# A change to a kernel

A Trainium2 kernel in raw Bass. Each change is traced through the code before it is run; then its result is given, and at the end why.

## The inputs

From the reference program:

~~~python
D_MODEL = 2048
BATCH = 1
SEQ = 256
DEPTH = 1
N_META = 16
RWKV_HEAD = 64
RWKV_HEADS = D_MODEL // RWKV_HEAD
RWKV_DIM = RWKV_HEADS * RWKV_HEAD
DECAY_LORA = 96
ICL_LORA = 96
GATE_LORA = 256
DECAY_SCALE = math.exp(-0.5)
GN_EPS = 64e-5
POOL_WINDOWS = (2, 4, 8, 16)
POOL_GROUPS = len(POOL_WINDOWS)
POOL_DIM = D_MODEL // 2
POOL_GROUP_DIM = POOL_DIM // POOL_GROUPS
N_BRANCHES = 2
RWKV_SPLITS = (RWKV_DIM, RWKV_DIM, RWKV_DIM, DECAY_LORA, ICL_LORA, GATE_LORA)
RWKV_COLS = sum(RWKV_SPLITS)
IN_COLS = RWKV_COLS + POOL_DIM + N_BRANCHES * D_MODEL
PEER_HEADS = 8
PEER_TOPK = 16
N_KEYS = 128
N_EXPERTS = N_KEYS * N_KEYS
PEER_KEY_DIM = 256
PEER_HALF = PEER_KEY_DIM // 2
PEER_BLOCK = 128
DN_ALPHA = (2.0 * DEPTH) ** 0.25
DN_BETA = (8.0 * DEPTH) ** -0.25
LN_EPS = 1e-5
kernel_name = 'hybrid_rwkv7_pool_peer_deepnorm'
_drawn_inputs = setup_inputs
def setup_inputs(seed: int = 0) -> dict:
    key = jax.random.key(seed)
    ks = iter(jax.random.split(key, 40))
    nrm = lambda shape, scale: jax.random.normal(next(ks), shape, jnp.float32) * scale
    uni = lambda shape, lo, hi: jax.random.uniform(next(ks), shape, jnp.float32, lo, hi)
    L, D = DEPTH, D_MODEL
    return {
        'x': nrm((BATCH, SEQ, D), 1.0),
        'meta_tokens': nrm((N_META, D), 1.0),
        'ln_in_g': 1.0 + nrm((D,), 0.05),
        'ln_in_b': nrm((D,), 0.05),
        'w_in': nrm((L, D, IN_COLS), D ** -0.5),
        'mu_shift': uni((L, RWKV_COLS), 0.0, 1.0),
        'w0': uni((L, RWKV_DIM), -4.0, 2.0),
        'w_w2': nrm((L, DECAY_LORA, RWKV_DIM), DECAY_LORA ** -0.5),
        'a0': nrm((L, RWKV_DIM), 0.5),
        'w_a2': nrm((L, ICL_LORA, RWKV_DIM), ICL_LORA ** -0.5),
        'w_g2': nrm((L, GATE_LORA, RWKV_DIM), GATE_LORA ** -0.5),
        'k_k': 0.85 + nrm((L, RWKV_DIM), 0.05),
        'k_a': 1.0 + nrm((L, RWKV_DIM), 0.05),
        'r_k': nrm((L, RWKV_HEADS, RWKV_HEAD), 0.1),
        'gn_g': 1.0 + nrm((L, RWKV_DIM), 0.05),
        'gn_b': nrm((L, RWKV_DIM), 0.05),
        'w_pool': nrm((L, POOL_GROUPS, POOL_GROUP_DIM, POOL_GROUP_DIM), POOL_GROUP_DIM ** -0.5),
        'pool_scale': 1.0 + nrm((L, POOL_DIM), 0.1),
        'b_gate': nrm((L, N_BRANCHES, D), 0.1),
        'w_branch_a': nrm((L, RWKV_DIM, D), RWKV_DIM ** -0.5),
        'w_branch_b': nrm((L, POOL_DIM, D), POOL_DIM ** -0.5),
        'w_out': nrm((L, D, D), DN_BETA * D ** -0.5),
        'ln1_g': 1.0 + nrm((L, D), 0.05),
        'ln1_b': nrm((L, D), 0.05),
        'w_q_peer': nrm((L, D, PEER_HEADS * PEER_KEY_DIM), D ** -0.5),
        'sub_keys': nrm((L, 2, N_KEYS, PEER_HALF), PEER_HALF ** -0.5),
        'u_table': nrm((L, N_EXPERTS, D), D ** -0.5),
        'v_table': nrm((L, N_EXPERTS, D), DN_BETA),
        'ln2_g': 1.0 + nrm((L, D), 0.05),
        'ln2_b': nrm((L, D), 0.05),
    }
def setup_inputs(seed=0):
    import zlib
    import numpy as np
    out = dict(_drawn_inputs(seed))
    spreads = {}
    factors = {}
    for name, (base, spread) in spreads.items():
        noise = np.random.default_rng([zlib.crc32(name.encode()), seed]).standard_normal(out[name].shape)
        drawn = base * np.exp(spread * noise) if base else spread * noise
        out[name] = __import__('jax').numpy.asarray(drawn.astype(out[name].dtype))
    for name, factor in factors.items():
        out[name] = (out[name] * factor).astype(out[name].dtype)
    return out
~~~

## The kernel

This version passes the check below. Parts that the changes do not touch are left out, as marked.

~~~python
import concourse.bass as bass
from concourse import mybir
from contextlib import ExitStack
import numpy as np
F32 = mybir.dt.float32
I32 = mybir.dt.int32
U32 = mybir.dt.uint32
F32R = mybir.dt.float32r
ALU = mybir.AluOpType
ACT = mybir.ActivationFunctionType
AX = mybir.AxisListType
P = 128
D = 2048
KT = D // P
META = 16
SEQ = 256
T = META + SEQ
TT = SEQ // P
# ... lines 19 to 21 left out
NCH = 5
# ... lines 23 to 34 left out
HEADS = 8
TOPK = 16
# ... lines 37 to 39 left out
C_ID, C_IOTA, NKEPT = 0, 128, 144
# ... lines 41 to 44 left out
HALF = CH // 2
ROW_ALIGN = 512
def constants():
    both = np.zeros((P, NKEPT + NCONST), np.float32)
    kept, c = both[:, :NKEPT], both[:, NKEPT:]
# ... lines 50 to 71 left out
class Core:
    def __init__(self, nc, ctx):
        self.nc, self.ctx, self.sems = nc, ctx, []
    def sem(self, name, kept=False):
        s = self.nc.alloc_semaphore(name)
        if not kept:
            self.sems.append(s)
        return s
# ... lines 80 to 82 left out
    def sb(self, name, shape, dt=F32, ctx=None, side="left", align=32):
        return (ctx or self.ctx).enter_context(self.nc.sbuf_tensor(name, shape, dt, side=side, align_bytes=align))
    def ps(self, name, shape, ctx):
        return ctx.enter_context(self.nc.psum_tensor(name, shape, F32))
    def open_weights(self, w, ctx):
        half = [P, KT // 2, P]
        self.w_raw, self.w_high, self.w_rest = ([self.sb(f"{n}{i}", half, ctx=ctx) for i in range(3)] for n in ("w_half", "w_half_high", "w_half_rest"))
        self.s_raw = [self.sem(f"w_half{i}", kept=True) for i in range(3)]
        self.s_rounded, self.s_split, self.s_used = (self.sem(n, kept=True) for n in ("w_half_rounded", "w_half_split", "w_half_used"))
        W, A, B = (x.rearrange("(k p) c -> p k c", p=P) for x in (w["w_in"][0], w["w_branch_a"][0], w["w_branch_b"][0]))
# ... lines 93 to 98 left out
    def open_routing(self):
# ... lines 100 to 106 left out
        self.sc, self.sc2 = self.sb("scores", [P, TT, 2, N_KEYS]), self.sb("scores_left", [P, 2, N_KEYS])
        self.sv, self.si, self.sif = self.sb("side_best", [P, 2, TOPK]), self.sb("side_index", [P, 2, TOPK], U32), self.sb("side_index_f", [P, 2, TOPK])
        self.cand, self.cand2 = self.sb("candidates", [P, TOPK, TOPK]), self.sb("candidates_left", [P, TOPK * TOPK])
        self.tv, self.ti = self.sb("top", [P, TOPK]), self.sb("top_pos", [P, TOPK], U32)
        self.pij, self.pf = self.sb("top_side_pos", [P, 2, TOPK], U32), self.sb("top_side_pos_f", [P, 2, TOPK])
        self.hot = self.sb("one_hot", [P, 2, TOPK, TOPK])
        self.ef, self.ex = self.sb("expert_sides", [P, 2, TOPK]), self.sb("expert_f", [P, TOPK])
        self.s_s, self.s_scored, self.s_shift, self.s_exp, self.s_idx = (self.sem(f"route_{n}") for n in ("scores", "scored", "shift", "exp", "idx"))
# ... lines 115 to 120 stand in the diff
    def query_part(self, h, i, kt):
        return self.query_w[h % 3][2 * kt // KT][:, kt % (KT // 2), i * P:(i + 1) * P]
    def load_half(self, sp, g):
        src, h, c0 = self.halves[g]
        wait(sp, self.s_split, g - 2)
        sp.dma_start(self.w_raw[g % 3][:], src[:, h * KT // 2:(h + 1) * KT // 2, c0:c0 + P]).then_inc(self.s_raw[g % 3], 16)
    def round_half(self, act, g):
        wait(act, self.s_used, g - 2)
        act.wait_ge(self.s_raw[g % 3], 16 * (g // 3) + 16)
        self.nc.scalar.copy(self.w_high[g % 3][:].bitcast(F32R), self.w_raw[g % 3][:]).then_inc(self.s_rounded, 1)
    def rest_half(self, dve, g):
        dve.wait_ge(self.s_rounded, g + 1)
        rest_bits(self.nc.vector, self.w_rest[g % 3][:], self.w_raw[g % 3][:], self.w_high[g % 3][:]).then_inc(self.s_split, 1)
def wait(eng, sem, value):
    if not isinstance(value, int) or value > 0:
        eng.wait_ge(sem, value)
def leading_bits(nc, high, x):
    return nc.vector.tensor_copy(high.bitcast(F32R), x)
def rest_bits(eng, low, x, high):
    return eng.tensor_tensor(low.bitcast(F32R), x, high, ALU.subtract)
def split(nc, high, low, x):
# ... lines 142 to 144 left out
def product(nc, out, wts, x, start, stop):
    (wh, wl), (xh, xl) = wts, x
    for n, (a, b) in enumerate(((wh, xh), (wh, xl), (wl, xh))):
        mm = nc.tensor.matmul(out, a.bitcast(F32R), b.bitcast(F32R), start=start and n == 0, stop=stop and n == 2)
    return mm
def front_stage(k, w):
    nc = k.nc
    with ExitStack() as ctx:
        sb = lambda name, shape: k.sb(name, shape, ctx=ctx)
        lraw, lhigh, lrest = (sb(f"lora_weights{n}", [P, KT, POOL0 - LORA0]) for n in ("", "_high", "_rest"))
        turned = [sb(f"x_turned{i}", [P, KT, P]) for i in range(TT)]
        meta_turned = sb("meta_turned", [P, KT, META])
        raw, gb_raw, gb = sb("raw_vectors", [P, 2, P]), sb("ln_in_rows", [2 * KT, P]), sb("ln_in_vectors", [P, 2 * KT])
# ... lines 158 to 160 left out
        tp = [*k.project, k.ps("turn", [P, 512], ctx)]
        pv = k.ps("turn_vectors", [P, 512], ctx)
        pp = [k.ps(f"lora_project{i}", [P, T], ctx) for i in range(4)]
        s_meta, s_x = k.sem("in_meta"), [k.sem("in_x0"), k.sem("in_x1")]
        s_id, s_gb_raw, s_gb_turn, s_gb = k.sem("in_identity"), k.sem("in_ln_rows"), k.sem("in_ln_turned"), k.sem("in_ln_vectors")
        s_const, s_zero, s_raw, s_pv, s_om = (k.sem(f"in_{n}") for n in ("const", "zero", "raw", "vectors_turned", "one_minus_mu"))
        s_var, s_rstd, s_h = k.sem("in_var"), k.sem("in_rstd"), k.sem("in_h")
        s_turn, s_meta_ev, s_ev, s_hT = k.sem("in_turned"), k.sem("in_meta_evacuated"), k.sem("in_evacuated"), k.sem("in_hT")
        s_w, s_wround, s_wsplit = [k.sem(f"lora_w{g}") for g in range(4)], k.sem("lora_rounded"), k.sem("lora_split")
        s_mm, s_own, s_mix, s_wide = k.sem("lora_projected"), k.sem("lora_own"), k.sem("lora_mixed"), k.sem("in_gamma_beta")
        ident = k.kept[:, C_ID:C_ID + P]
# ... lines 172 to 174 left out
        QK, HK = KT // 4, KT // 2
        block = ctx.enter_context(nc.Block())
        @block.sync
        def _(sp):
            for t in range(TT):
                sp.dma_start(k.h[:, t, :], w["x"][0, t * P:(t + 1) * P, :]).then_inc(s_x[t], 16)
            src = w["w_in"][0].rearrange("(k p) c -> p k c", p=P)
            for g in range(4):
                sp.dma_start(lraw[:, QK * g:QK * g + QK, :], src[:, QK * g:QK * g + QK, LORA0:POOL0]).then_inc(s_w[g], 16)
            for g in range(3):
                k.load_half(sp, g)
            sp.dma_start(k.const[:], w["consts"][:, NKEPT:NKEPT + NCONST]).then_inc(s_const, 16)
            for n, (dst, g) in enumerate(((gam, "ln_in_g"), (bet, "ln_in_b"))):
                sp.wait_ge(s_hT, 2 + PIECES.index((n, 3)))
                sp.dma_start(dst, row_broadcast(w[g])).then_inc(s_wide, 16)
            for g in range(3, 6):
                k.load_half(sp, g)
            sp.wait_ge(s_const, 16)
        @block.gpsimd
        def _(pool):
            mu = w["mu_shift"][0, 0:3 * D].rearrange("(r c) -> r c", c=P)
            nc.gpsimd.memset(raw[:], 0.0).then_inc(s_zero, 1)
# ... lines 197 to 203 left out
            for r in rows:
                done = 0
                while done < r.shape[0]:
                    n = min(r.shape[0] - done, P - at % P)
                    pool.dma_start(raw[at % P:at % P + n, at // P, :], r[done:done + n, :]).then_inc(s_raw, 16)
# ... lines 209 to 213 left out
        def _(pe):
            pe.wait_ge(s_id, 16)
            pe.wait_ge(s_gb_raw, 32)
            nc.tensor.transpose(pv[:, 256:256 + 2 * KT], gb_raw[:], ident[0:2 * KT, 0:2 * KT]).then_inc(s_gb_turn, 1)
# ... lines 218 to 221 left out
            def turn(n):
# ... lines 223 to 226 left out
                if n > 2:
                    pe.wait_ge(s_ev, n - 2)
# ... lines 229 to 236 left out
            nc.tensor.transpose(pv[:, P:2 * P], raw[:, 1, :], ident).then_inc(s_pv, 1)
            def project(i, g):
# ... lines 239 to 243 left out
            def quarter_ready(g):
                pe.wait_ge(s_hT, 1 + TT * (g + 1))
# ... lines 246 to 253 left out
            for i in ORDER4:
# ... lines 255 to 258 left out
                mm.then_inc(s_mm, 1)
            for kt in range(KT):
                g, kh = divmod(kt, HK)
                if kh == 0:
                    pe.wait_ge(k.s_split, g + 1)
                mm = product(nc, k.project[0][:, 0:T], (k.w_high[g][:, kh, :], k.w_rest[g][:, kh, :]),
                             (k.hT_high[:, kt, :], k.hT[:, kt, :]), kt == 0, kt == KT - 1)
                if kh == HK - 1:
                    mm.then_inc(k.s_used, 1)
        @block.scalar
        def _(act):
            act.dma_start(xm, w["meta_tokens"]).then_inc(s_meta, 16)
            act.dma_start(k.kept[:], w["consts"][:, 0:NKEPT]).then_inc(s_id, 16)
# ... lines 272 to 279 left out
            nc.scalar.copy(gb[:], pv[:, 256:256 + 2 * KT]).then_inc(s_gb, 1)
            def round_lora(g):
                act.wait_ge(s_w[g], 16)
                nc.scalar.copy(lhigh[:, QK * g:QK * g + QK, :].bitcast(F32R), lraw[:, QK * g:QK * g + QK, :]).then_inc(s_wround, 1)
# ... lines 284 to 286 left out
            for n, (t, q) in enumerate(PIECES):
# ... lines 288 to 292 left out
                for j in range(4):
                    kt = 4 * q + j
                    ins = nc.scalar.activation(turned[t][:, kt, :], tp[(n + 1) % 3][:, j * P:(j + 1) * P], ACT.Identity,
# ... lines 296 to 319 left out
        def _(dve):
# ... lines 321 to 335 left out
            def rounded(n):
# ... lines 337 to 394 left out
            def residual(g, op, t):
                v.tensor_tensor(k.h[:, t, :], k.h[:, t, :], g, op)
# ... lines 397 to 448 left out
def rwkv_stage(k, w):
    nc = k.nc
    with ExitStack() as ctx:
        sb = lambda name, shape: k.sb(name, shape, ctx=ctx)
        two = lambda name, shape: [sb(f"{name}{i}", shape) for i in range(2)]
        three = lambda name, shape: [sb(f"{name}{i}", shape) for i in range(3)]
        HK = KT // 2
# ... lines 456 to 524 left out
        def _(pe):
            at, lead = [KT], [KT]
            def f(n, b, par):
                for _ in range(n):
# ... lines 529 to 531 left out
                    tile, kt = divmod(at[0], KT)
                    g, kh = divmod(at[0], HK)
# ... lines 534 to 744 left out
        def _(dve):
# ... lines 746 to 819 left out
            def Z(i, p, par):
                if i == 0:
# ... lines 822 to 826 left out
                    n.tensor_tensor(yb[:], yb[:], block_mask(C_M1 + HALF, NCH), ALU.add).then_inc(q["Y"], 1)
# ... lines 828 to 842 left out
            def T_(i, p, par):
                wait(dve, q["WT"], p * 5 + i)
                c0 = chunks(i).start
                if i in CARRIED:
                    both = inv[1][:, 0:TP].rearrange("p (c b t) -> p b c t", b=2, t=HALF)
                    n.tensor_tensor(yz[:], yz[:], both, ALU.add).then_inc(q["Y"], 1)
# ... lines 849 to 853 left out
                add = c3(inv[1][:, c0 * HALF:NCH * HALF], HALF)
                if i == LEVELS - 1:
                    wait(dve, q["Yfull"], p + 1)
                    y = ys[par][:, c0:, HALF:CH]
                    n.tensor_tensor(y, y, add, ALU.add).then_inc(q["Y"], 1)
                    return
                n.tensor_tensor(yb[:, c0:], yb[:, c0:], add, ALU.add).then_inc(q["Y"], 1)
# ... lines 861 to 866 left out
            def s_(c, p, par):
                if c < NCH - 1:
# ... lines 869 to 871 left out
                    if c:
                        ins = n.scalar_tensor_tensor(out=new, in0=s_ps, scalar=end, in1=spc[:], op0=ALU.mult, op1=ALU.add)
                    else:
                        ins = n.tensor_scalar(new, s_ps, end, None, ALU.mult)
                    ins.then_inc(q["S"], 1)
# ... lines 877 to 894 left out
            def gy(_, p, par):
# ... lines 896 to 898 left out
                rest_bits(n, k.ya_rest[:, p, :], yc[:], k.ya_high[:, p, :]).then_inc(q["done"], 1)
# ... lines 900 to 923 left out
def quarter(c):
    return slice(c * 512, (c + 1) * 512)
def row_broadcast(v):
    return v.rearrange("(a d) -> a d", a=1).to_broadcast((P, D))
def merge_stage(k, w):
    nc = k.nc
    groups = len(POOL_WINDOWS)
    with ExitStack() as ctx:
        HK = KT // 2
        parts = [(n, h) for n, kts in enumerate((KT, KT, KT, KT // 2)) for h in range(kts // HK)]
        PARTS = len(parts)
        gt = [k.sb(f"merge_gates{i}", [P, 2, SEQ], ctx=ctx) for i in range(2)]
        ps = [[k.project[n] if (i, n) in ((0, 0), (0, 1)) else k.ps(f"merge_ps{i}{n}", [P, 512], ctx) for n in range(4)] for i in range(2)]
        wm = k.pool_mix
        earlier = list(k.sems)
        s_wm, s_mix, s_window = [k.sem(f"pool_wm{g}") for g in range(groups)], k.sem("pool_mixed"), k.sem("pool_window")
        sums = [k.const[:, i * T:(i + 1) * T] for i in range(2)]
# ... lines 941 to 946 stand in the diff
            return ps[1][m // 2][:, m % 2 * SEQ:m % 2 * SEQ + SEQ]
        @block.sync
        def _(sp):
            for g in range(groups):
                sp.dma_start(wm[:, g, :, :], w["w_pool"][0, g].rearrange("(j p) d -> p j d", p=P)).then_inc(s_wm[g], 16)
            for g in range(first + GATES + 3, last):
# ... lines 953 to 959 stand in the diff
                hs = [j for j, (o, _) in enumerate(parts) if o == n]
                for j in hs:
                    g = first + m * PARTS + j
                    pe.wait_ge(k.s_split, g + 1)
                    for kh in range(HK):
                        kt = parts[j][1] * HK + kh
                        mm = product(nc, ps[m % 2][n][:, 0:SEQ], [x[g % 3][:, kh, :] for x in (k.w_high, k.w_rest)],
# ... lines 967 to 969 left out
                    mm.then_inc(k.s_used, 1)
# ... lines 971 to 981 left out
            for m in range(KT):
                wait(pe, s_done, m - 1)
                if m == 1:
                    pe.wait_ge(s_yb, 2 * groups)
                if m:
                    tile(m, 0, h)
                    tile(m, 1, h)
                tile(m, 2, (k.ya_high, k.ya_rest), None if m else mix)
# ... lines 990 to 995 stand in the diff
                for j, (n, h) in enumerate(parts):
                    g = first + m * PARTS + j
                    if first + GATES + 2 <= g + 3 < last:
                        k.round_half(act, g + 3)
                    if j == 0 and m:
                        act.wait_ge(s_sum, m)
                        nc.scalar.copy(k.mT_high[:, m - 1, :].bitcast(F32R), gt[(m - 1) % 2][:, 0, :]).then_inc(s_high, 1)
                    if n < 2 and h == 1:
                        wait(act, s_done, m - 1)
# ... lines 1005 to 1010 stand in the diff
                            nc.scalar.activation(k.ybT_high[:, y, :].bitcast(F32R), mixed(y), ACT.Copy,
                                                 scale=k.pool_scale[:, y:y + 1]).then_inc(s_yb_high, 1)
            act.wait_ge(s_sum, KT)
            nc.scalar.copy(k.mT_high[:, KT - 1, :].bitcast(F32R), gt[(KT - 1) % 2][:, 0, :]).then_inc(s_high, 1)
        @block.vector
        def _(dve):
            v = nc.vector
# ... lines 1018 to 1023 stand in the diff
                    g = first + m * PARTS + j
                    if first + GATES + 1 <= g + 3 < last:
                        k.rest_half(dve, g + 3)
                    if j == 0 and m:
                        keep(m - 1)
                    if m == 0 and j == 3:
                        for y in range(2 * groups):
# ... lines 1031 to 1040 stand in the diff
                        v.drain()
                        v.tensor_tensor(gt[m % 2][:, 0, :], gt[m % 2][:, 0, :], gt[m % 2][:, 1, :], ALU.add).then_inc(s_sum, 1)
            keep(KT - 1)
def residual(k, x, ps):
    return k.nc.vector.scalar_tensor_tensor(out=x, in0=x, scalar=ALPHA, in1=ps, op0=ALU.mult, op1=ALU.add)
def exps(k, act, h, t):
    act.wait_ge(k.s_shift, 2 * h + t + 1)
    k.nc.scalar.activation(k.gates[:, t, h, :], k.gates[:, t, h, :], ACT.Exp).then_inc(k.s_exp, 1)
# ... lines 1049 to 1062 left out
def route(k, dve, h, t):
# ... lines 1064 to 1074 left out
    v.tensor_tensor(k.gates[:, t, h, :], tv[:], tv[:, 0:1].to_broadcast((P, TOPK)), ALU.subtract).then_inc(k.s_shift, 1)
# ... lines 1076 to 1086 left out
    v.scalar_tensor_tensor(out=ex[:], in0=ef[:, 0], scalar=float(N_KEYS), in1=ef[:, 1], op0=ALU.mult, op1=ALU.add)
    d()
    v.tensor_copy(k.idx[:, t, h, :], ex[:]).then_inc(k.s_idx, 1)
def out_stage(k, w):
    nc = k.nc
    NB, QK = D // 512, KT // 4
# ... lines 1093 to 1102 stand in the diff
        s_pair_turn, s_pair, s_side_mm, s_side = (k.sem(n) for n in ("mean_std_turn", "mean_std", "side_mm", "side"))
        vec_raw, pair = k.cand2[0:2 * KT, 0:P], k.tv[:, 0:2]
# ... lines 1105 to 1121 stand in the diff
                        sp.dma_start(vec_raw[i * KT:(i + 1) * KT, :], w[name][0].rearrange("(r c) -> r c", c=P)).then_inc(s_key_in, 16)
                if g in (4, 5):
                    k.load_query(sp, w, 0, g - 4)
                if g in (7, 8):
                    dst, src = ((k.gam, "ln1_g"), (k.bet, "ln1_b"))[g - 7]
                    sp.dma_start(dst[:], row_broadcast(w[src][0])).then_inc(k.s_gb, 16)
                if g in (11, 13):
                    k.load_query(sp, w, 2, g // 2 - 5)
            for i in range(2):
                sp.wait_ge(s_split, QUARTERS - 1 + i)
                k.load_query(sp, w, 1, i)
        @block.tensor
# ... lines 1134 to 1140 stand in the diff
                    mm = part(n, q4, t, kh)
                return mm
            def turn(c):
                pe.wait_ge(s_ev, TT * c + 1)
                if c == 1:
# ... lines 1146 to 1151 left out
            def query(c):
                if c == 0:
                    pe.wait_ge(k.s_query_w[0], 32)
                for kt in range(4 * c, 4 * c + 4):
                    pe.wait_ge(s_tc, kt + 1)
                    for i in range(2):
# ... lines 1158 to 1168 stand in the diff
                for t in range(TT):
                    if q4 == 0 and n > 1:
                        pe.wait_ge(s_ev, TT * (n - 2) + t + 1)
                    mm = whole(n, q4, t)
                    if q4 == 3 and t == 0:
                        mm.then_inc(s_mm, 1)
                if q4 < 3:
                    mm.then_inc(s_used, 1)
# ... lines 1177 to 1182 stand in the diff
                    nc.tensor.transpose(tp[0][:, 2 * P:2 * P + 2 * KT], vec_raw, ident[0:2 * KT, 0:2 * KT]).then_inc(s_key_turn, 1)
                if n and q4 == 1:
                    turn(n - 1)
                if n and q4 == 3:
                    query(n - 1)
            last = NB - 1
            for q4 in range(4):
                pe.wait_ge(s_split, 4 * last + q4 + 1)
                if q4 == 0:
                    pe.wait_ge(s_ev, TT * (last - 2) + 1)
                mm = whole(last, q4, 0)
                if q4 == 1:
                    turn(last - 1)
            mm.then_inc(s_mm, 1)
            query(last - 1)
            turn(last)
            pe.wait_ge(s_ev, TT * (last - 2) + 2)
# ... lines 1200 to 1206 stand in the diff
                mm = nc.tensor.matmul(tp[0][0:2, i * P:(i + 1) * P], k.qT[i][:, GB], k.kT[:, i, :], start=True, stop=True)
            mm.then_inc(s_side_mm, 1)
            part(last, 0, 1, 2)
            pe.wait_ge(s_ev, TT * (last - 1) + 1)
            pe.wait_ge(s_pair, 1)
# ... lines 1212 to 1217 left out
            for q4 in range(1, 4):
                mm = whole(last, q4, 1)
            mm.then_inc(s_mm, 1)
        @block.scalar
        def _(act):
            def rounded(g):
                if g >= 4:
# ... lines 1225 to 1245 stand in the diff
                if g == 8:
                    act.wait_ge(s_key_turn, 1)
                    nc.scalar.copy(k.kT[:], tp[0][:, 0:2 * P].rearrange("p (s c) -> p s c", s=2)).then_inc(s_key, 1)
                    nc.scalar.copy(k.h1T[:, :, GB], tp[0][:, 2 * P:2 * P + 2 * KT].rearrange("p (c k) -> p k c", c=2)).then_inc(s_key, 1)
# ... lines 1250 to 1256 left out
            for i in range(2):
                nc.scalar.copy(k.qT[i][:, 0:P + 2], raw_query[i][:, 0:P + 2]).then_inc(s_q, 1)
            act.wait_ge(s_side_mm, 1)
            nc.scalar.copy(side, tp[0][0:2, 0:2 * P].rearrange("p (s c) -> p s c", s=2)).then_inc(s_side, 1)
            act.wait_ge(s_smm, 1)
            for i in range(2):
                ins = nc.scalar.activation(k.sc[:, 0, i, :], score[i], ACT.Copy, scale=k.rs[:, 0, 2:3])
            ins.then_inc(k.s_s, 1)
            exps(k, act, 0, 0)
        @block.vector
# ... lines 1267 to 1277 stand in the diff
                nc.vector.drain()
                nc.vector.bn_stats(k.stats[:, 0, NB - 1, :], x(NB - 1))
                norm_variance(nc, k.stats[:, 0], k.mv[:, 0], k.rs[:, 0]).then_inc(s_var, 1)
                nc.vector.tensor_scalar(pair[:, 0:1], k.mv[:, 0, 0:1], -1.0, None, ALU.mult)
                dve.wait_ge(s_rt, 1)
                norm_refine(nc, k.rs[:, 0])
                nc.vector.tensor_tensor(pair[:, 1:2], k.rs[:, 0, 0:1], k.rs[:, 0, 2:3], ALU.mult).then_inc(s_rstd, 1)
                dve.wait_ge(k.s_gb, 32)
# ... lines 1286 to 1300 stand in the diff
                    evacuate(n, t)
                nc.vector.drain()
                for t in range(TT):
                    nc.vector.bn_stats(k.stats[:, t, n, :], k.h[:, t, quarter(n)])
                for g in range(4 * n + 7, min(4 * n + 11, QUARTERS)):
# ... lines 1306 to 1308 left out
def route_peer_stage(k, w, out):
    nc = k.nc
    RU, RV, RD, UNIT = 6, 5, 8, 4
    AHEAD = 3
    TAIL = UNIT
    SLOTS = TT * HEADS * TOPK
    UNITS = SLOTS // UNIT
    PER_HEAD = TOPK // UNIT
    PER_TILE = UNITS // TT
    CLOSER = PER_TILE + 8
# ... lines 1319 to 1326 stand in the diff
        gam, bet, stats, mv, rs = k.gam, k.bet, k.stats, k.mv, k.rs
        y, rows = (k.third[:, i * KT // 2:(i + 1) * KT // 2, :].rearrange("p k c -> p (k c)") for i in range(2))
        pick = sb("row_of_two", [2, 2, P])
        acc0, late = k.bank[0:4], k.bank[4:8]
        acc, pq, pk = (acc0, late), late[0:2], late[2:4]
        s_tp, s_tc, s_h, s_h0 = k.sem("peer_turn"), k.sem("peer_turned"), k.sem("ln1_second"), k.sem("ln1_first")
        s_qmm, s_q, s_smm, s_s = k.sem("route_q_mm"), k.sem("route_q"), k.sem("route_s_mm"), k.s_s
        s_scored, s_idx, s_exp, s_gate = k.s_scored, k.s_idx, k.s_exp, k.sem("route_gate")
        s_var1, s_rt1 = k.sem("ln1_second_var"), k.sem("ln1_second_root")
        s_u = [k.sem(f"up_arrived{i}") for i in range(RU)]
        s_v = [k.sem(f"down_arrived{i}") for i in range(RV)]
        s_dot, s_gelu, s_weight, s_diag, s_added = k.sem("peer_dot"), k.sem("peer_gelu"), k.sem("peer_weight"), k.sem("peer_diag"), k.sem("peer_added")
        s_tail = k.sem("peer_tail")
        s_pick, s_row, s_wide = k.sem("row_pick"), k.sem("ln2_row"), k.sem("ln2_wide")
        WIDE_MM, WIDE_COPY = (PER_TILE - 8, PER_TILE - 4), (PER_TILE - 4, PER_TILE)
        s_aid, s_gb, s_var, s_root, s_norm, s_out = k.sem("peer_aid"), k.sem("ln2_rows"), k.sem("peer_var"), k.sem("peer_root"), k.sem("peer_norm"), k.sem("peer_out")
        ident = k.kept[:, C_ID:C_ID + P]
# ... lines 1344 to 1347 left out
        def last(t, c):
# ... lines 1349 to 1355 left out
        def _(sp):
            for h in range(3, HEADS):
                sp.wait_ge(s_qmm, 2 * (h - 3) + 2)
                for i in range(2):
                    k.load_query(sp, w, h, i)
            sp.wait_ge(s_qmm, 2 * max(range(2, HEADS, 3)) + 2)
            for i, n in enumerate(("ln2_g", "ln2_b")):
                sp.dma_start(rows[i:i + 1, :], w[n]).then_inc(s_gb, 16)
            for t in range(TT):
                for i, c in enumerate(WRITE[t]):
                    sp.wait_ge(s_norm, 4 * t + i + 1)
                    sp.dma_start(out[0, t * P:(t + 1) * P, quarter(c)], y[:, quarter(c)]).then_inc(s_out, 16)
            sp.wait_ge(s_out, 16 * 4 * TT)
        @block.gpsimd
        def _(pool):
            for u in range(UNITS + 1):
                for i in range(UNIT):
                    if u < UNITS:
                        n = UNIT * u + i
                        t, h, j = place(n)
                        if j == 0:
# ... lines 1377 to 1389 stand in the diff
            def query(h, part, parts):
                for m in range(2 * KT * part // parts, 2 * KT * (part + 1) // parts):
                    i, kt = divmod(m, KT)
                    if kt == 0:
                        pe.wait_ge(k.s_query_w[h % 3], 32 * (h // 3) + 32)
                        pe.wait_ge(s_q, 2 * h - 1 + i)
                    mm = nc.tensor.matmul(pq[i][:, 0:SEQ], k.query_part(h, i, kt), k.h1T[:, kt, :], start=(kt == 0), stop=(kt == KT - 1))
                    if kt == KT - 1:
                        mm.then_inc(s_qmm, 1)
            def score(h, where=range(TT)):
# ... lines 1400 to 1409 left out
            def second_head(t):
                for i in range(2):
# ... lines 1412 to 1414 left out
                    for kt in range(KT):
                        if i == 0 and t == 0 and kt % 4 == 0:
                            pe.wait_ge(s_tc, kt // 4 + 1)
# ... lines 1418 to 1421 left out
            def widen(i):
                if i == 0:
                    pe.wait_ge(s_gb, 32)
                    pe.wait_ge(s_pick, 2)
                    pe.wait_ge(s_q, 2 * HEADS)
                    pe.wait_ge(s_s, 2 * HEADS)
                else:
                    pe.wait_ge(s_wide, 4)
                for c in range(4):
                    nc.tensor.matmul(late[c][:], pick[:, i, :], rows[0:2, quarter(c)], start=True, stop=True).then_inc(s_row, 1)
# ... lines 1432 to 1458 left out
            for u in range(UNITS):
# ... lines 1460 to 1463 left out
                for i in range(UNIT):
                    n = UNIT * u + i
                    t = n // (HEADS * TOPK)
                    pe.wait_ge(s_v[n % RV], 16 * (n // RV) + 16)
# ... lines 1468 to 1488 left out
        def _(act):
            def query(h):
                for i in range(2):
                    act.wait_ge(s_qmm, 2 * h + i + 1)
                    act.wait_ge(s_smm, h)
                    nc.scalar.copy(k.qT[i][:], pq[i][:, 0:SEQ]).then_inc(s_q, 1)
            def scores(h, t):
# ... lines 1496 to 1498 left out
                for i in range(2):
                    ins = nc.scalar.copy(k.sc[:, t, i, :], pk[i][:, t * P:(t + 1) * P])
                ins.then_inc(s_s, 1)
# ... lines 1502 to 1506 left out
            def second_tile():
                turned(1)
                for i in range(2):
                    act.wait_ge(s_qmm, i + 1)
                    nc.scalar.copy(k.qT[i][:, P:SEQ], pq[i][:, P:SEQ]).then_inc(s_q, 1)
# ... lines 1512 to 1514 left out
            def diagonal(u):
                act.wait_ge(s_weight, u + 1)
                for n in range(UNIT * u, UNIT * (u + 1)):
                    if n >= RD:
                        act.wait_ge(s_added, n - RD + 1)
                    nc.scalar.activation(dg[n % RD][:], ident, ACT.Copy, scale=weights[:, n:n + 1]).then_inc(s_diag, 1)
# ... lines 1521 to 1525 left out
            for u in range(UNITS):
# ... lines 1527 to 1544 left out
                if u in WIDE_COPY:
                    i = WIDE_COPY.index(u)
                    for c in range(4):
                        act.wait_ge(s_row, 4 * i + c + 1)
                        nc.scalar.copy((gam, bet)[i][:, quarter(c)], late[c][:]).then_inc(s_wide, 1)
# ... lines 1550 to 1556 left out
        def _(dve):
            v, d = nc.vector, nc.vector.drain
            v.tensor_scalar(aid[:], ident, ALPHA, None, ALU.mult).then_inc(s_aid, 1)
            for i in range(2):
                v.tensor_copy(pick[:, i, :], ident[0:2, i:i + 1].to_broadcast((2, P))).then_inc(s_pick, 1)
            def gate(h, t):
                dve.wait_ge(s_exp, 2 * h + t + 1)
                v.tensor_reduce(gsum[:], k.gates[:, t, h, :], AX.X, ALU.add)
                d()
                v.reciprocal(grec[:], gsum[:])
                d()
# ... lines 1568 to 1574 stand in the diff
                dve.wait_ge(s_gelu, u + 1)
                dve.wait_ge(s_gate, 2 * h + t + 1)
                v.tensor_tensor(weights[:, UNIT * u:UNIT * (u + 1)], dots[:, UNIT * u:UNIT * (u + 1)], k.gates[:, t, h, j:j + UNIT],
                                ALU.mult).then_inc(s_weight, 1)
            def second_norm(c):
                x = lambda c: k.h[:, 1, quarter(c)]
                norm_scale(nc, x(c), rs[:, 1], bet[:, quarter(c)]).then_inc(s_h, 1)
# ... lines 1582 to 1584 left out
            def finish(part):
                if part == 0:
                    dve.wait_ge(s_added, HEADS * TOPK)
# ... lines 1588 to 1602 left out
                for c in own:
                    norm_scale(nc, y[:, quarter(c)], rs[:, 0], bet[:, quarter(c)]).then_inc(s_norm, 1)
            def tail():
# ... lines 1606 to 1609 left out
                for n in range(SLOTS - TAIL, SLOTS):
                    d()
                    dve.wait_ge(s_v[n % RV], 16 * (n // RV) + 16)
# ... lines 1613 to 1626 left out
                for c in WRITE[1]:
                    norm_scale(nc, y[:, quarter(c)], rs[:, 1], bet[:, quarter(c)]).then_inc(s_norm, 1)
# ... lines 1629 to 1631 left out
            for c in range(2, 4):
                norm_scale(nc, k.h[:, 0, quarter(c)], rs[:, 0], bet[:, quarter(c)]).then_inc(s_h0, 1)
# ... lines 1634 to 1667 left out
def program(nc, w, out):
    ctx = ExitStack()
    with ctx:
        k = Core(nc, ctx)
        k.lora_tiles = ((LORA0, DECAY_LORA), (LORA0 + DECAY_LORA, ICL_LORA),
                        (POOL0 - GATE_LORA, P), (POOL0 - P, P))
        k.kept = k.sb("constants_kept", [P, NKEPT])
# ... lines 1675 to 1680 stand in the diff
            k.pool_scale = k.sb("pool_scale_t", [P, POOL_DIM // P], ctx=front)
# ... lines 1682 to 1688 stand in the diff
            k.project = [k.ps(f"project{i}", [P, 512], gates) for i in range(2)]
            front_stage(k, w)
            k.ya_high, k.ya_rest = (k.sb(f"yaT_{n}", [P, KT, SEQ], ctx=front) for n in ("high", "rest"))
            k.pool_in = k.sb("pool_in", [P, POOL_DIM // P, T], ctx=front)
            rwkv_stage(k, w)
            k.ybT = k.sb("ybT", [P, KT // 2, SEQ], ctx=front)
            k.ybT_high = k.sb("ybT_high", [P, KT // 2, SEQ], ctx=front)
            k.out_raw = [k.sb(f"out_w{i}", [P, 4, 512], side="right") for i in range(2)]
            merged = ExitStack()
            with ExitStack() as pool:
                k.pool_mix = k.sb("pool_mix", [P, len(POOL_WINDOWS), 2, 2 * P], ctx=pool, side="right")
# ... lines 1700 to 1705 stand in the diff
        k.open_routing()
        with ExitStack() as banks:
            k.bank = [k.ps(f"bank{i}", [P, 512], banks) for i in range(8)]
            with merged:
                out_stage(k, w)
            route_peer_stage(k, w, out)
_INS = ["x", "meta_tokens", "ln_in_g", "ln_in_b", "w_in", "mu_shift", "w0", "w_w2", "a0", "w_a2", "w_g2", "k_k", "k_a", "r_k",
        "gn_g", "gn_b", "w_pool", "pool_scale", "b_gate", "w_branch_a", "w_branch_b", "w_out", "ln1_g", "ln1_b", "w_q_peer",
        "sub_keys", "u_table", "v_table", "ln2_g", "ln2_b"]
def kernel(**inputs):
# ... lines 1716 to 1727 left out
~~~

## The check

Each version is built for the chip and then run in the instruction-level simulator with its race detector on. The run must end, and the outputs must be finite and agree with the reference within bounds. A version can fail by a data race, a semaphore race, a deadlock, NaN or inf, wrong values, a read of memory that it has not written, or a refusal by the build. The simulator fills memory that was never written with NaN and refuses most reads of bytes that still belong to an earlier tile. The race detector takes semaphore waits and drains, with what follows from them, as order. Queue order serves between TensorE's matmuls and transposes, except in the row-tile case below; on another engine it does not order a compute instruction's write after an earlier compute instruction's read, whatever the distance. It also counts as data races, when nothing orders them, two engines on one PSUM bank and 32-partition quadrant, reads included; two matmuls from different row tiles of one tiling mode into one bank and quadrant; and two Pool instructions in which different Q7 cores both read or both write the same 16 partitions, the cores being counted from each operand's start partition. A wait on an engine's compute instruction covers its earlier compute instructions. Most reads of SBUF or PSUM bytes last written under another tensor's name are refused, padding included.

## Change 1, to the kernel above

~~~diff
--- before.py
+++ after.py
@@ -115,6 +115,12 @@
         self.keys, self.kT = self.sb("keys", [P, 2, P]), self.sb("keysT", [P, 2, P])
         self.qT = [self.sb(f"queryT{i}", [P, SEQ]) for i in range(2)]
         self.s_query_w, self.s_gb = [self.sem(f"query_w{i}") for i in range(3)], self.sem("ln1_gamma_beta")
+    def out_part(self, t, i):
+        return t[:].rearrange("p k t -> p (k t)")[:, 2048 * i:2048 * (i + 1)].rearrange("p (k c) -> p k c", c=512)
+    def load_out(self, sp, w, g):
+        n, q4 = divmod(g, 4)
+        src = w["w_out"][0].rearrange("(k p) c -> p k c", p=P)
+        sp.dma_start(self.out_raw[g % 2][:], src[:, 4 * q4:4 * q4 + 4, quarter(n)]).then_inc(self.s_out_w[g % 2], 16)
     def load_query(self, eng, w, h, i):
         src = w["w_q_peer"][0].rearrange("(k p) c -> p k c", p=P)
         eng.dma_start(self.query_w[h % 3][i], src[:, i * KT // 2:(i + 1) * KT // 2, h * 2 * P:(h + 1) * 2 * P]).then_inc(self.s_query_w[h % 3], 16)
@@ -941,6 +947,8 @@
         s_yb_high, s_yb = k.sem("pool_y_high"), k.sem("pool_y")
         s_gate, s_sum, s_high, s_done = k.sem("merge_gate"), k.sem("merge_sum"), k.sem("merge_high"), k.sem("merge_done")
         first, last = k.merge_at, k.merge_at + KT * PARTS
+        out_parts = [[k.out_part(x, i) for i in range(2)] for x in (k.hT, k.hT_high)]
+        gates_read = last - PARTS + 4
         k.release_sems(earlier)
         block = ctx.enter_context(nc.Block())
         def mixed(m):
@@ -953,7 +961,10 @@
                 k.load_half(sp, g)
                 if g == first + 14:
                     for i in range(2):
-                        sp.dma_start(k.out_raw[i][:], w["w_out"][0].rearrange("(k p) c -> p k c", p=P)[:, 4 * i:4 * i + 4, 0:512]).then_inc(k.s_out_w[i], 16)
+                        k.load_out(sp, w, i)
+            for g in range(2, 4):
+                sp.wait_ge(k.s_out_split, g - 1)
+                k.load_out(sp, w, g)
         @block.tensor
         def _(pe):
             def tile(m, n, xs, between=None):
@@ -990,6 +1001,14 @@
                 if m == 0:
                     pe.wait_ge(s_yb, 2 * groups)
                 tile(m, 3, (k.ybT_high, k.ybT))
+            pe.wait_ge(k.s_out_split, 1)
+            pe.wait_ge(s_sum, KT - 1)
+            pe.wait_ge(s_done, 4)
+            for kh in range(4):
+                for t in range(TT):
+                    mm = product(nc, ps[0][t][:], [x[:, kh, t * P:(t + 1) * P] for x in (k.mT_high, k.mT)],
+                                 [x[:, kh, :] for x in out_parts[0]], kh == 0, False)
+            mm.then_inc(k.s_out_used, 1)
         @block.scalar
         def _(act):
             for m in range(KT):
@@ -1005,6 +1024,11 @@
                         act.wait_ge(k.s_used, g + 1)
                         nc.scalar.activation(gt[m % 2][:, n, :], ps[m % 2][n][:, 0:SEQ], ACT.Sigmoid,
                                              bias=k.vec[:, V_BG0 + n, m:m + 1]).then_inc(s_gate, 1)
+                    if m == KT - 1 and (n, h) == (2, 0):
+                        act.wait_ge(k.s_used, gates_read)
+                        for i in range(2):
+                            act.wait_ge(k.s_out_w[i], 16)
+                            nc.scalar.copy(out_parts[i][0].bitcast(F32R), k.out_raw[i][:]).then_inc(k.s_out_round, 1)
                     if m == 0 and j == 3:
                         for y in range(2 * groups):
                             act.wait_ge(s_mix, y // 2 * 2 + 2)
@@ -1018,6 +1042,9 @@
             def keep(m):
                 dve.wait_ge(s_high, m + 1)
                 rest_bits(v, k.mT[:, m, :], gt[m % 2][:, 0, :], k.mT_high[:, m, :]).then_inc(s_done, 1)
+            def rest_out(i):
+                dve.wait_ge(k.s_out_round, i + 1)
+                rest_bits(v, out_parts[i][1], k.out_raw[i][:], out_parts[i][0]).then_inc(k.s_out_split, 1)
             pool_window(nc, k.pool_in[:, 2 * groups - 1, :], sums, POOL_WINDOWS[-1]).then_inc(s_window, 1)
             for m in range(KT):
                 for j, (n, h) in enumerate(parts):
@@ -1031,10 +1058,14 @@
                             dve.wait_ge(s_yb_high, y // 2 * 2 + 2)
                             v.scalar_tensor_tensor(out=k.ybT[:, y, :].bitcast(F32R), in0=mixed(y), scalar=k.pool_scale[:, y:y + 1],
                                                    in1=k.ybT_high[:, y, :], op0=ALU.mult, op1=ALU.subtract).then_inc(s_yb, 1)
+                    if m == KT - 1 and (n, h) == (2, 1):
+                        rest_out(0)
                     if n == 2 and h == 1:
                         dve.wait_ge(s_gate, 2 * m + 2)
                         dve.wait_ge(k.s_used, g + 1)
                         v.tensor_tensor(gt[m % 2][:, 0, :], gt[m % 2][:, 0, :], ps[m % 2][2][:, 0:SEQ], ALU.mult)
+                    if m == KT - 1 and n == 3:
+                        rest_out(1)
                     if n == 3:
                         dve.wait_ge(k.s_used, g + 1)
                         v.tensor_tensor(gt[m % 2][:, 1, :], gt[m % 2][:, 1, :], ps[m % 2][3][:, 0:SEQ], ALU.mult)
@@ -1093,10 +1124,11 @@
     QUARTERS = 4 * NB
     with ExitStack() as ctx:
         raw = k.out_raw
-        wh, wt = ([k.sb(f"out_w{n}{i}", [P, QK, 512], ctx=ctx) for i in range(4)] for n in ("_high", "_rest"))
-        tp, ps = k.bank[0:4], (k.bank[4:6], k.bank[6:8])
-        s_w, s_first_round, s_first = k.s_out_w, k.sem("out_first_rounded"), k.sem("out_first_split")
-        s_round, s_split, s_used, s_mm, s_ev = (k.sem(f"out_{n}") for n in ("rounded", "split", "used", "mm", "evacuated"))
+        wh, wt = ([k.out_part(k.hT_high, n) if i == 1 else k.sb(f"out_w{('_high', '_rest')[n]}{i}", [P, QK, 512], ctx=ctx)[:] for i in range(4)]
+                  for n in range(2))
+        tp, ps = k.bank[0:4], (k.bank[0:2], k.bank[6:8], k.bank[4:6], k.bank[6:8])
+        s_w, s_round, s_split, s_used = k.s_out_w, k.s_out_round, k.s_out_split, k.s_out_used
+        s_mm, s_ev = (k.sem(f"out_{n}") for n in ("mm", "evacuated"))
         s_key_in, s_key_turn, s_key = k.sem("key_in"), k.sem("key_turn"), k.sem("key")
         s_var, s_rt, s_rstd, s_tp, s_tc = (k.sem(f"ln1_{n}") for n in ("var", "root", "rstd", "turn", "turned"))
         s_qmm, s_q, s_smm = k.sem("first_query_mm"), k.sem("first_query"), k.sem("first_score_mm")
@@ -1105,17 +1137,16 @@
         flat = k.hot[:].rearrange("p i n a -> p (i n a)")
         side, pair_t = flat[0:2, 0:2 * P].rearrange("p (s c) -> p s c", s=2), flat[0:2, 2 * P:3 * P]
         raw_query = tp[2:4]
-        score = (tp[1][:, 0:P], ps[0][0][:, 0:P])
+        score = (tp[1][:, 0:P], ps[2][0][:, 0:P])
         GB = slice(P, P + 2)
-        W = w["w_out"][0].rearrange("(k p) c -> p k c", p=P)
         ident = k.kept[:, C_ID:C_ID + P]
         block = ctx.enter_context(nc.Block())
         @block.sync
         def _(sp):
             for g in range(2, QUARTERS):
-                n, q4 = divmod(g, 4)
-                wait(sp, s_split, g - 1)
-                sp.dma_start(raw[g % 2][:], W[:, q4 * QK:(q4 + 1) * QK, quarter(n)]).then_inc(s_w[g % 2], 16)
+                if g > 3:
+                    sp.wait_ge(s_split, g - 1)
+                    k.load_out(sp, w, g)
                 if g == 3:
                     sp.dma_start(k.keys[:], w["sub_keys"][0].rearrange("s k c -> k s c")).then_inc(s_key_in, 16)
                     for i, name in enumerate(("ln1_g", "ln1_b")):
@@ -1134,7 +1165,7 @@
         def _(pe):
             def part(n, q4, t, kh):
                 g, kt = 4 * n + q4, q4 * QK + kh
-                return product(nc, ps[n % 2][t][:], [x[:, kt, t * P:(t + 1) * P] for x in (k.mT_high, k.mT)],
+                return product(nc, ps[n][t][:], [x[:, kt, t * P:(t + 1) * P] for x in (k.mT_high, k.mT)],
                                (wh[g % 4][:, kh, :], wt[g % 4][:, kh, :]), kt == 0, kt == KT - 1)
             def whole(n, q4, t):
                 for kh in range(QK):
@@ -1158,11 +1189,6 @@
                         mm = nc.tensor.matmul(raw_query[i][:, 0:P + 2], k.query_part(0, i, kt), k.h1T[:, kt, 0:P + 2],
                                               start=(kt == 0), stop=(kt == KT - 1))
                 return mm
-            for kh in range(QK):
-                (pe.wait_ge(s_first, kh + 1) if kh < QK - 1 else pe.wait_ge(s_split, 1))
-                for t in range(TT):
-                    mm = part(0, 0, t, kh)
-            mm.then_inc(s_used, 1)
             for g in range(1, QUARTERS - 4):
                 n, q4 = divmod(g, 4)
                 pe.wait_ge(s_split, g + 1)
@@ -1177,6 +1203,7 @@
                 else:
                     mm.then_inc(s_mm, 1)
                 if g == 4:
+                    pe.wait_ge(s_ev, TT)
                     pe.wait_ge(s_key_in, 48)
                     for i in range(2):
                         nc.tensor.transpose(tp[0][:, i * P:(i + 1) * P], k.keys[:, i, :], ident)
@@ -1200,7 +1227,7 @@
             part(last, 0, 1, 0)
             query(last).then_inc(s_qmm, 1)
             pe.wait_ge(s_rstd, 1)
-            nc.tensor.transpose(ps[0][1][0:2, 0:P], pair, ident).then_inc(s_pair_turn, 1)
+            nc.tensor.transpose(ps[2][1][0:2, 0:P], pair, ident).then_inc(s_pair_turn, 1)
             part(last, 0, 1, 1)
             for i in range(2):
                 pe.wait_ge(s_q, i + 1)
@@ -1225,21 +1252,17 @@
                     n, q4 = divmod(g - 4, 4)
                     (act.wait_ge(s_used, 3 * n + q4 + 1) if q4 < 3 else act.wait_ge(s_mm, TT * n + 2))
                 act.wait_ge(s_w[g % 2], 16 * (g // 2) + 16)
-                nc.scalar.copy(wh[g % 4][:].bitcast(F32R), raw[g % 2][:]).then_inc(s_round, 1)
+                nc.scalar.copy(wh[g % 4].bitcast(F32R), raw[g % 2][:]).then_inc(s_round, 1)
             def root(t):
                 act.wait_ge(s_var, t + 1)
                 nc.scalar.activation(k.rs[:, t, 2:3], k.rs[:, t, 1:2], ACT.Sqrt).then_inc(s_rt, 1)
-            act.wait_ge(s_w[0], 16)
-            for kh in range(QK):
-                ins = nc.scalar.copy(wh[0][:, kh, :].bitcast(F32R), raw[0][:, kh, :])
-                (ins.then_inc(s_first_round, 1) if kh < QK - 1 else ins.then_inc(s_round, 1))
             def turned(c):
                 act.wait_ge(s_tp, c + 1)
                 for j in range(4):
                     kt = 4 * c + j
                     nc.scalar.activation(k.h1T[:, kt, 0:P], tp[(c + 1) % 2][:, j * P:(j + 1) * P], ACT.Copy,
                                          scale=k.h1T[:, kt, P:P + 1]).then_inc(s_tc, 1)
-            for g in range(1, QUARTERS):
+            for g in range(2, QUARTERS):
                 rounded(g)
                 if g == 4:
                     nc.scalar.activation(k.rs[:, 0, 3:4], ident[:, 0:1], ACT.Sqrt)
@@ -1267,11 +1290,11 @@
         def _(dve):
             def rest(g):
                 dve.wait_ge(s_round, g + 1)
-                rest_bits(nc.vector, wt[g % 4][:], raw[g % 2][:], wh[g % 4][:]).then_inc(s_split, 1)
+                rest_bits(nc.vector, wt[g % 4], raw[g % 2][:], wh[g % 4]).then_inc(s_split, 1)
             def evacuate(n, t):
                 dve.wait_ge(s_mm, TT * n + t + 1)
                 x = k.h[:, t, quarter(n)]
-                residual(k, x, ps[n % 2][t][:]).then_inc(s_ev, 1)
+                residual(k, x, ps[n][t][:]).then_inc(s_ev, 1)
             def first_tile():
                 x = lambda c: k.h[:, 0, quarter(c)]
                 evacuate(NB - 1, 0)
@@ -1286,15 +1309,12 @@
                 dve.wait_ge(s_tp, 4)
                 norm_centre(nc, x(0), x(0), k.mv[:, 0], k.gam[:, quarter(0)])
                 dve.wait_ge(s_pair_turn, 1)
-                nc.vector.tensor_copy(pair_t, ps[0][1][0:2, 0:P]).then_inc(s_pair, 1)
+                nc.vector.tensor_copy(pair_t, ps[2][1][0:2, 0:P]).then_inc(s_pair, 1)
                 norm_centre(nc, x(1), x(1), k.mv[:, 0], k.gam[:, quarter(1)])
                 nc.vector.drain()
                 for c in range(2):
                     norm_scale(nc, x(c), k.rs[:, 0], k.bet[:, quarter(c)])
-            for kh in range(QK):
-                (dve.wait_ge(s_first_round, kh + 1) if kh < QK - 1 else dve.wait_ge(s_round, 1))
-                rest_bits(nc.vector, wt[0][:, kh, :], raw[0][:, kh, :], wh[0][:, kh, :]).then_inc(s_first if kh < QK - 1 else s_split, 1)
-            for g in range(1, 7):
+            for g in range(2, 7):
                 rest(g)
             for n in range(NB - 1):
                 for t in range(TT):
@@ -1319,8 +1339,9 @@
     with ExitStack() as ctx:
         sb = lambda name, shape, dt=F32: k.sb(name, shape, dt, ctx=ctx)
         gsum, grec = sb("gate_sum", [P, 1]), sb("gate_rsum", [P, 1])
-        ur = [k.sb(f"up_rows{i}", [P, D], ctx=ctx, align=ROW_ALIGN) for i in range(RU)]
-        vr = [k.sb(f"down_rows{i}", [P, D], ctx=ctx, align=ROW_ALIGN) for i in range(RV)]
+        ur = [k.sb(f"up_rows{i}", [P, D], ctx=ctx, align=ROW_ALIGN)[:] for i in range(RU)]
+        vr = [k.sb(f"down_rows{i}", [P, D], ctx=ctx, align=ROW_ALIGN)[:] for i in range(RV - 2)]
+        vr += [nc.alloc_sbuf_tensor_at(f"down_rows{RV - 2 + i}", [P, D], F32, offset=k.hT_high_at + 4 * D * i)[:] for i in range(2)]
         dg = [sb(f"diagonal{i}", [P, P]) for i in range(RD)]
         dots, weights = sb("dots", [P, SLOTS]), sb("weights", [P, SLOTS])
         aid = sb("alpha_identity", [P, P])
@@ -1377,13 +1398,13 @@
                             pool.wait_ge(s_idx, 2 * h + t + 1)
                         if n >= RU:
                             pool.wait_ge(s_dot, n - RU + 1)
-                        pool.indirect_dma_start(ur[n % RU][:], None, w["u_table"][0],
+                        pool.indirect_dma_start(ur[n % RU], None, w["u_table"][0],
                                                 bass.IndirectOffsetOnAxis(ap=k.idx[:, t, h, j:j + 1], axis=0)).then_inc(s_u[n % RU], 16)
                     for n in due(u)[len(due(u)) * i // UNIT:len(due(u)) * (i + 1) // UNIT]:
                         t, h, j = place(n)
                         if n >= RV:
                             pool.wait_ge(s_added, n - RV + 1)
-                        pool.indirect_dma_start(vr[n % RV][:], None, w["v_table"][0],
+                        pool.indirect_dma_start(vr[n % RV], None, w["v_table"][0],
                                                 bass.IndirectOffsetOnAxis(ap=k.idx[:, t, h, j:j + 1], axis=0)).then_inc(s_v[n % RV], 16)
         @block.tensor
         def _(pe):
@@ -1568,7 +1589,7 @@
                 v.tensor_scalar(k.gates[:, t, h, :], k.gates[:, t, h, :], grec[:], None, ALU.mult).then_inc(s_gate, 1)
             def dot(n):
                 dve.wait_ge(s_u[n % RU], 16 * (n // RU) + 16)
-                v.tensor_tensor_reduce(ur[n % RU][:], ur[n % RU][:], k.h[:, n // (HEADS * TOPK), :], 1.0, 0.0, ALU.mult, ALU.add,
+                v.tensor_tensor_reduce(ur[n % RU], ur[n % RU], k.h[:, n // (HEADS * TOPK), :], 1.0, 0.0, ALU.mult, ALU.add,
                                        dots[:, n:n + 1]).then_inc(s_dot, 1)
             def weigh(u):
                 t, h, j = place(UNIT * u)
@@ -1675,6 +1696,8 @@
         k.h = k.sb("h", [P, TT, D])
         k.idx = k.sb("experts", [P, TT, HEADS, TOPK], I32)
         k.gates = k.sb("gates", [P, TT, HEADS, TOPK])
+        k.hT_high_at = -(-nc.sbuf_base // 32) * 32
+        k.hT_high = k.sb("hT_high", [P, KT, T])
         with ExitStack() as front:
             k.const = k.sb("constants", [P, NCONST], ctx=front)
             k.vec = k.sb("vectors", [P, NVEC, PAIRS], ctx=front)
@@ -1682,7 +1705,6 @@
             k.mu_lora = k.sb("mu_lora", [P, 4], ctx=front)
             k.om_lora = k.sb("one_minus_mu_lora", [P, 4], ctx=front)
             k.hT = k.sb("hT", [P, KT, T], ctx=front)
-            k.hT_high = k.sb("hT_high", [P, KT, T], ctx=front)
             k.lora = k.sb("lora", [P, 4, T], ctx=front)
             k.open_weights(w, front)
             gates = ExitStack()
@@ -1700,6 +1722,7 @@
             k.mT = k.sb("mergedT", [P, KT, SEQ], ctx=merged, side="right")
             k.mT_high = k.sb("mergedT_high", [P, KT, SEQ], ctx=merged, side="right")
             k.s_out_w = [k.sem(f"out_w{i}", kept=True) for i in range(2)]
+            k.s_out_round, k.s_out_split, k.s_out_used = (k.sem(f"out_{n}", kept=True) for n in ("rounded", "split", "used"))
             with gates:
                 merge_stage(k, w)
         k.h1T = k.sb("h1T", [P, KT, SEQ])
~~~

### Trace

1. Hunks in order.
   - `out_part` gives two [P,4,512] views of a [P,16,272] tensor. `load_out` loads quarter g into `out_raw[g%2]` and adds 16 to `s_out_w[g%2]`.
   - Merge: `out_parts` over `hT` and `hT_high`; `gates_read`; SP loads quarters 0 to 3; PE starts output group 0 in `ps[0][0:2]`; ACT rounds and DVE splits quarters 0 and 1.
   - `out_stage`: `wh[1]`, `wt[1]` become views of `hT_high`; the banks of `ps` are reassigned; the three counting semaphores are shared with merge; the first-quarter code goes; a wait `s_ev >= TT` appears at g == 4; `ps[0]` becomes `ps[2]` in score and pair.
   - Peer: two of the five `down_rows` (RV = 5) lie over `hT_high`; `ur`, `vr` are APs.
   - Program: `hT_high` moves to the permanent context, with three kept semaphores.

2. Sizes of the views. One partition of `hT` holds 16*272 = 4352 floats. The parts are 0..2047 and 2048..4095, both inside. Each is 4*512, matching `out_raw` and the 512-column moving operand. `out_parts[0]` is high and rest of quarter 0 in `hT`; `out_parts[1]` is quarter 1 in `hT_high`. In `out_stage`, `wh[1] = k.out_part(k.hT_high, 0)` and `wt[1] = k.out_part(k.hT_high, 1)` agree and keep the tensor's name. Quarter 0 is consumed inside merge, so `hT` may be freed afterwards.

3. Does ACT overwrite `hT` while gate matmuls still read it? PARTS is 2+2+2+1 = 7. At m = 15 the parts run from last-7, and j = 0..3 are the gate parts. Completing j = 3 makes `k.s_used` last-7+4, which is exactly `gates_read = last - PARTS + 4`. PE calls `tile(m, 0, h)`, `tile(m, 1, h)` before tile 2 when m > 0, so that count covers every gate read. The DVE write of the second half waits on `s_out_round`, which ACT raises after that wait. The order holds by semaphores.

4. Can that wait deadlock? ACT sits at (2,0), j = 4. Its last rounding, `g + 3 = last - 1`, was issued at j = 3; DVE's last `rest_half` likewise, before `rest_out(0)` at j = 5. The gate tiles need only earlier splits and `s_done` 14, supplied by `keep(13)`. ACT then needs `s_out_w[i]` at 16, loaded at g = first + 14, long before. PE's tiles 2 and 3 do not wait on the output weights. Nothing circular remains.

5. Raw buffer reuse. SP waits `s_out_split >= 1` for quarter 2 into `out_raw[0]` and `>= 2` for quarter 3. The split increment follows DVE's read, itself after ACT's round. `s_out_w[0]` goes 16 then 32; the 32 cannot arrive before the 16 was consumed. In `out_stage`, `rounded(2)` waits 16*1+16 = 32. Quarter 3 waits 32 on the other semaphore, and quarter 4 needs split 3. One load is outstanding per semaphore.

6. PE's early group. `ps[0][0]` and `ps[0][1]` are the `project` banks, last read by the m = 14 sigmoids. `pe.wait_ge(s_sum, KT - 1)` needs sums for m = 0..14; sum 14 follows DVE's `s_gate` wait for both gates of m = 14. So the readers are finished. `s_done >= 4` gives `mT` columns 0..3, and `keep` waits on `s_high`, which gives `mT_high` 0..3. Only kh 0..3 are used. `kh == 0` sets start, stop stays False. Tile 15 is in `ps[1]`, so other engines use other banks.

7. Does the accumulation reach the same bytes? `out_stage` continues in `k.bank[0:2]`, with `kt == 0` false for g = 1..3. `project0` and `project1` appear first among the printed PSUM tensors, then front, rwkv and merge tensors come and go; `bank0..7` take all eight banks in order. With two full-bank tensors allocated first, the pairs coincide. TensorE's own bits decide add or overwrite, and the Trainium skill's PSUM page says those bits belong to physical PSUM, so tensors aliasing a bank share them. The name changes from `project0` to `bank0` between start and continuation.

8. Is that name change a refused read? The engine that reads the finished sum is DVE, in `residual`, and the last writer of all 512 columns is then a matmul into `bank0`. The accumulate itself is a TensorE write whose old value is governed by the bits. Whether the simulator counts its internal add as a read under another name is not printed. This stays a residual risk.

9. Counts in `out_stage`. `s_out_used` is 1 from merge; g = 1, 2 bring 2, 3; g = 4 brings 4. `rounded(4)` needs `s_used` 1, `rounded(5)` 2, `rounded(6)` 3, `rounded(7)` `s_mm` 2. `s_round` and `s_split` start at 2, and the loops start at g = 2. The removed first-quarter waits were for work now ordered in merge, with split 2 awaited by g = 1. `wh[0]` is first written at g = 4, before `whole(1,0,t)` reads it.

10. Banks 0 and 1 are now both `ps[0]` and `tp[0:2]`. Key transposes at g = 4 write `tp[0]` and follow `pe.wait_ge(s_ev, TT)`, so both n = 0 evacuations are complete. `turn(0)` writes `tp[1]`, and its own wait is only `s_ev >= 1`; is bank 1 still being read? It is issued at g = 5, after the `s_ev >= 2` wait on the same PE queue, which closes it. DVE reaches those evacuations after `rest(6)`, which needs only `s_used` 3 from g = 2, so the new wait cannot lock.

11. Remaining groups. n = 1 uses banks 6,7; n = 2 banks 4,5; n = 3 banks 6,7 again after `TT * (n - 2) + t + 1`, meaning evacuation of n = 1. The last group's explicit waits, 3 and 4, match. The second half of `score` and the pair transpose use banks 4 and 5, as before the change; `s_rstd` comes after the n = 2 evacuations in DVE's stream, and that increment covers them.

12. Peer rows. `hT_high_at` rounds `nc.sbuf_base` up to 32, the default of `sb`, immediately before the allocation. Two rows take 16384 of 17408 bytes. Each row is wholly gathered under its own name before its first use, guarded by `s_v`. The views in `out_stage` were read in an earlier stage. Growth in both late stages is about 17408 - 16384 = 1024 bytes before alignment; a full total cannot be formed. In the front stages the bytes only move.

13. Weighing. The data order closes everywhere traced, with `gates_read` and the g = 4 `s_ev` wait closing the riskiest reuses. What remains is the cross-name PSUM accumulation, `alloc_sbuf_tensor_at` over a live tensor, and 1 KiB of space. No printed line turns any of them into a fault, so a pass is the likelier forecast.

Verdict before the run: it passes the check (chance of passing: 71 in 100).

### Result

The version read memory that it had not written, or went out of bounds.

~~~text
RuntimeError: Attempt to read data for psum tensor bank0 (id: 21) accessed memory that's potentially conflicting with
  - project0 (line 86, 
~~~

## Trying a fix

The message refuses a read through `bank0` (id 21) of PSUM bytes that conflict with `project0`, whose allocation is at line 86, in `ps`. Step 8 left this open. Merge starts output group 0 with kh 0..3 in `ps[0][0:2]`, the `project` banks, with stop False. The `gates` stack then closes, and `out_stage` goes on at g = 1 in `k.bank[0:2]`, with `kt == 0` false, so its first accumulate reads the old sum under another name. The change set this off by splitting one group over both. `project1` and `bank1` repeat the slip at t = 1. One tensor must carry each sum: keeping both `project` tensors open as banks 0 and 1 mends both and leaves the early matmuls in merge.

~~~diff
--- before.py
+++ after.py
@@ -1709,5 +1709,5 @@
             k.open_weights(w, front)
             gates = ExitStack()
-            k.project = [k.ps(f"project{i}", [P, 512], gates) for i in range(2)]
+            k.project = [k.ps(f"project{i}", [P, 512], ctx) for i in range(2)]
             front_stage(k, w)
             k.ya_high, k.ya_rest = (k.sb(f"yaT_{n}", [P, KT, SEQ], ctx=front) for n in ("high", "rest"))
@@ -1729,5 +1729,5 @@
         k.open_routing()
         with ExitStack() as banks:
-            k.bank = [k.ps(f"bank{i}", [P, 512], banks) for i in range(8)]
+            k.bank = [*k.project, *(k.ps(f"bank{i}", [P, 512], banks) for i in range(2, 8))]
             with merged:
                 out_stage(k, w)
~~~

Start, continuation and evacuation of group 0 now name the same two tensors, which outlive merge. Eight full banks remain in the late stages, two kept and six new, and the front stages hold what they held. Waits and counts are unchanged, and `tp[0:2]` is written anew before each later read. The remaining risk is a fault the refusal hid, above all in the `down_rows` laid over `hT_high`, or an assumption in left-out lines. Chance of passing: 85 in 100.

The patched version passed the check.

The pass confirms that one live tensor per sum closes the refusal; the patched version was not run on a chip. The two hunks were tested only together. The patch lengthens the lifetime of the two tensors, adds no order and gives up no overlap; the stack `gates` stays, now empty. If the banks coincide as step 7 argues, the matmuls do the same work at the same addresses as before, so the patch only satisfies the checker's rule on names and removes no fault that a chip would meet. The forecast's "before each later read" rests partly on left-out lines of `turn`.

## Why change 1 failed

The deciding rule is the check's: "Most reads of SBUF or PSUM bytes last written under another tensor's name are refused, padding included". Before the change, group 0 began and ended in `out_stage`, in `k.bank[4:6]`, under one name.

On a chip, the Trainium skill's PSUM page says, `has_written` bits belong to physical PSUM and aliasing tensors share them; no printed matmul enters those banks between merge's group and g = 1. The failing version on a chip: not run.

The trace in hindsight. Step 8 stopped short. It reached the exact place and wrote "Whether the simulator counts its internal add as a read under another name is not printed", then left it as residual risk. The check prints the rule on names, and a matmul that accumulates without a start has a result that depends on the old bytes. DVE's later read of a bank rewritten under the new name does not answer for that earlier use.

Step 7 stands: the banks coincide, and it noted that the name changes. Its argument from the hardware bits says nothing about the checker's names. Step 13 therefore wrongly said that no printed line made this a fault.

Steps 3, 9 and 10 hold: `gates_read` is last - 3, the `s_out_used` values 1, 2, 3, 4 match the round waits, and the `s_ev` wait at g = 4 precedes the `tp` writes. The patched version passed with all three left as they were.

To carry over. When a change splits a PSUM accumulation group across two stages, check that the same live tensor holds it from the starting matmul to the evacuation; a fresh allocation on the same bank keeps the hardware bits but fails this checker's rule on names.
